# A change to a kernel

A Trainium2 kernel in Tile. Each change is traced through the code before it is run; then its result is given, and at the end why.

## The inputs

From the reference program:

~~~python
D_MODEL = 1024
BATCH = 1
SEQ = 1024
DEPTH = 2
F32 = jnp.float32
GDN_HEADS = 6
GDN_DK = 64
GDN_DV = 64
GDN_CONV = 5
GDN_CHUNK = 64
GDN_QK_W = GDN_HEADS * GDN_DK
GDN_W = GDN_HEADS * GDN_DV
GDN_QKV_W = 2 * GDN_QK_W + GDN_W
MLA_HEADS = 6
MLA_NOPE = 64
MLA_ROPE = 32
MLA_V = 64
MLA_Q_RANK = 192
MLA_KV_RANK = 128
MLA_QBLOCK = 128
ROPE_THETA = 10000.0
MLA_W = MLA_HEADS * MLA_V
RWKV_HEADS = 4
RWKV_HD = 64
RWKV_DECAY_LORA = 64
RWKV_ICLR_LORA = 64
RWKV_W = RWKV_HEADS * RWKV_HD
RWKV_SHIFT_W = 3 * RWKV_W + RWKV_DECAY_LORA + RWKV_ICLR_LORA
RWKV_LN_EPS = 64e-5
D_MIX = GDN_W + MLA_W + RWKV_W
NORM_EPS = 1e-6
N_IN = sum(width for _, width in IN_LAYOUT)
DEPTH_2 = 1
N_META = 16
D_CONV = D_MODEL
CONV_WIDTH = 31
HG_HEADS = 8
HG_DK = 128
HG_DV = D_MODEL // HG_HEADS
D_HK = HG_HEADS * HG_DK
D_HV = HG_HEADS * HG_DV
CHUNK = 64
EPS = 1e-6
SPLIT_SIZES = (D_CONV, D_CONV, D_CONV, D_HK, D_HK, D_HV, D_HV, D_MODEL, D_MODEL)
_first_inputs = second_inputs
def setup_inputs(seed=0):
    out = dict(first_inputs(seed))
    for name, value in second_inputs(seed + 1).items():
        if name != "x":
            out[name + "_2"] = value
    return out
def setup_inputs(seed=0):
    import zlib
    import numpy as np
    out = dict(_drawn_inputs(seed))
    spreads = {}
    factors = {'gdn_norm_g': 3.007,
     'mla_q_norm_g': 8.0,
     'mla_kv_norm_g': 8.0,
     'rwkv_k_k': 3.812,
     'rwkv_k_a': 3.398,
     'rwkv_ln_g': 4.195,
     'rwkv_ln_b': 3.82}
    for name, (base, spread) in spreads.items():
        noise = np.random.default_rng([zlib.crc32(name.encode()), seed]).standard_normal(out[name].shape)
        drawn = base * np.exp(spread * noise) if base else spread * noise
        out[name] = jnp.asarray(drawn.astype(out[name].dtype))
    for name, factor in factors.items():
        out[name] = (out[name] * factor).astype(out[name].dtype)
    return out
~~~

## The kernel

This version passes the check below. Parts that the changes do not touch are left out, as marked.

~~~python
import math
from contextlib import ExitStack
import numpy as np
import concourse.bacc as bacc
import concourse.bass as bass
import concourse.tile as tile
from concourse import mybir
from concourse._compat import with_exitstack
from concourse.bass_utils import run_bass_kernel_spmd
F32 = mybir.dt.float32
F32R = mybir.dt.float32r
I32 = mybir.dt.int32
# ... lines 13 to 15 left out
PSUM = bass.MemoryType.PSUM
DRAM = bass.MemoryType.DRAM
T = 1024
NST = 16
CH = 64
HALVES = [slice(0, 512), slice(512, 1024)]
def constants():
    cols, at = [], {}
# ... lines 24 to 27 left out
        at[name] = (sum(c.shape[1] for c in cols), a.shape[1])
# ... lines 29 to 31 left out
    gt = (i64[:, None] > i64[None, :]).astype(np.float32)
# ... lines 33 to 40 left out
    lt = gt.T
# ... lines 42 to 71 left out
class K:
# ... lines 73 to 75 left out
    def pool(self, name, bufs=1, **kw):
        return self.ctx.enter_context(self.tc.tile_pool(name=name, bufs=bufs, **kw))
    def c(self, name):
        a, n = CAT[name]
        return self.cst[:, a : a + n]
    def psum(self, ex, **banks):
        return [
            ex.enter_context(self.tc.tile_pool(name=self.name(nm), bufs=b, space=PSUM, reuse_waits="tile"))
            for nm, b in banks.items()
        ]
# ... lines 86 to 88 left out
def b3(ap, n):
    return ap.unsqueeze(2).broadcast_to([ap.shape[0], ap.shape[1], n])
def rsqrt_to(k, out, src, bias_eps, bias_ln="zero", scale=1.0):
    nc = k.nc
    nc.scalar.activation(out, src, AF.Ln, bias=k.c(bias_eps), scale=scale)
    nc.scalar.activation(out, out, AF.Exp, bias=k.c(bias_ln), scale=-0.5)
def gdn_prep(k, misc, prm, eg_dram):
# ... lines 96 to 119 left out
    ps = k.ps.tile([128, 512], F32, tag="mm", name=k.name("ps"))
# ... lines 121 to 127 left out
    gs = k.small.tile([128, 2, 96], F32, tag="gs", name=k.name("gs"))
    ex = k.small.tile([128, 3, 96], F32, tag="ex", name=k.name("ex"))
    pv = ps.rearrange("p (s f) -> p s f", f=32)
    for d in range(2):
        h = slice(d * 64, d * 64 + 64)
        for kind in range(2):
            o = 12 * kind + 6 * d
            src = pv[h, :, o : o + 6].rearrange("p s (h z) -> p h s z", z=2)
            if d:
                src = src[:, :, :, ::-1]
            nc.vector.tensor_copy(gs[h, kind, :].rearrange("p (h s z) -> p h s z", h=3, z=2), src)
    ps2 = k.ps.tile([128, 512], F32, tag="mm", name=k.name("ps"))
    for i, m in enumerate(("trif", "mseg", "bones")):
        nc.tensor.matmul(ps2[:, i * 96 : i * 96 + 96], lhsT=k.c(m), rhs=gs[:, 0, :], start=True, stop=True)
    nc.scalar.activation(ex.rearrange("p a b -> p (a b)"), ps2[:, :288], AF.Exp)
    return gs, ex
def conv5(k, eng, out, pad, w):
# ... lines 145 to 219 stand in the diff
                for z in range(2):
# ... lines 221 to 230 stand in the diff
        o = lan[p] if q < 2 else lan[p].rearrange("p r c -> p c r")
# ... lines 232 to 239 stand in the diff
        p = slice(q * 32, q * 32 + 32)
        i0 = (q % 2) * 32
        src = xl[p] if q < 2 else xl[p].rearrange("p r c -> p c r")
# ... lines 243 to 258 stand in the diff
        for j in range(16):
            nn = b * 16 + j
            c = slice(j * 32, j * 32 + 32)
            nc.tensor.matmul(ps[0:32, c], lhsT=w[32:64, nn, :], rhs=xt[32:64, nn, 32:64], start=True, stop=True)
            nc.tensor.matmul(ps[96:128, c], lhsT=w[64:96, nn, :], rhs=xt[64:96, nn, 0:32], start=True, stop=True, tile_position=(64, 96))
# ... lines 264 to 313 stand in the diff
            h = slice(d * 64, d * 64 + 64)
            c = s if d == 0 else 15 - s
            cc = slice((c % 8) * 64, (c % 8) * 64 + 64)
# ... lines 317 to 354 stand in the diff
    nc = k.nc
    nl = lan.shape[0]
    x = pool.tile([nl, 32, 32], F32, tag="xl", name=k.name("xl"))
    nc.gpsimd.memset(x, 0.0)
    nc.gpsimd.memset(x.rearrange("p r c -> p (r c)")[:, ::33], 1.0)
    eng.tensor_scalar(x[:, 1:, 0:1], lan[:, 1:, 0:1], -1.0, None, op0=ALU.mult)
    for j in range(1, 31):
        m = 31 - j
        eng.tensor_scalar(x[:, j + 1 :, j : j + 1], lan[:, j + 1 :, j : j + 1], -1.0, None, op0=ALU.mult)
        t = pool.tile([nl, 256], F32, tag="lt", name=k.name("lt"))[:, : m * j].rearrange("p (r c) -> p r c", c=j)
# ... lines 365 to 375 left out
def load_shifted(k, raw, prm, i, c0, tag, pool=None):
    nc, g = k.nc, k.g
    pad = g.tile([128, T + 2], F32, tag="t4", name=k.name("pad"))
# ... lines 379 to 384 left out
def rwkv_prep(k, raw_wdad, prm):
# ... lines 386 to 388 left out
    c0, hw0, ha0, hka, oka, hrk = pc[:, 0:7], pc[:, 7:11], pc[:, 11:15], pc[:, 15:17], pc[:, 17:19], None
# ... lines 390 to 398 left out
    for sl in HALVES:
        nc.scalar.activation(wa[0:64, sl], wa[0:64, sl], AF.Tanh)
    return dict(c0=c0, hw0=hw0, ha0=ha0, hka=hka, oka=oka, hrk=hr, wa=wa)
def rwkv_features(k, gi, raw, prm, P):
    nc, g = k.nc, k.g
    n = k.name
    gs = slice(gi, gi + 1)
# ... lines 406 to 409 left out
    for sl in HALVES:
        sq = g.tile([128, 512], F32, tag="sq", name=n("sq"))
        nc.scalar.activation(sq, k_[:, sl], AF.Square, scale=prm("k_k")[:, gs])
        ps = k.ps.tile([128, 512], F32, tag="mm", name=n("ps"))
        nc.tensor.matmul(ps, lhsT=k.c("bones"), rhs=sq, start=True, stop=True)
# ... lines 415 to 417 left out
    return dict(r=r_, k=k_, v=v_, kk=kk, kms=kms)
# ... lines 419 to 421 left out
    gs = slice(gi, gi + 1)
# ... lines 423 to 429 left out
    for sl in HALVES:
        ps = k.ps.tile([128, 512], F32, tag="mm", name=n("ps"))
        nc.tensor.matmul(ps, lhsT=w2a2[0:64, d, gi * 128 : gi * 128 + 128], rhs=P["wa"][0:64, sl], start=True, stop=True)
        nc.scalar.activation(lw[:, sl], ps, AF.Tanh, bias=P["hw0"][:, ix : ix + 1], scale=0.5)
        ps = k.ps.tile([128, 512], F32, tag="mm", name=n("ps"))
        nc.tensor.matmul(ps, lhsT=w2a2[64:128, d, gi * 128 : gi * 128 + 128], rhs=P["wa"][64:128, sl], start=True, stop=True)
# ... lines 436 to 442 left out
    cv = v3(cum)
# ... lines 444 to 447 left out
    for sl in HALVES:
# ... lines 449 to 473 left out
            ps = k.ps.tile([128, 512], F32, tag="mm", name=n("ps"))
# ... lines 475 to 481 left out
    lanx = g.tile([128, 32, 32], F32, tag="lan", name=n("lan"))
    lan = lanx[0:64]
# ... lines 484 to 489 left out
    xl = lane_inverse(k, nc.vector, g, lan)
# ... lines 491 to 495 left out
        ps = k.ps.tile([128, 512], F32, tag="mm", name=n("ps"))
        for j in range(4):
            nc.tensor.transpose(ps[:, j * 128 : j * 128 + 128], rkf[:, b * 4 + j], k.c("ident"))
        nc.scalar.activation(flat(vz[up, cs]), ps[up], AF.Copy)
        ps = k.ps.tile([128, 512], F32, tag="mm", name=n("ps"))
        for j in range(4):
            c = b * 4 + j
            nc.tensor.transpose(ps[0:64, j * 128 : j * 128 + 128], v_[:, c * 64 : c * 64 + 64], k.c("ident"))
        nc.scalar.activation(flat(vz[0:64, cs]), ps[0:64], AF.Copy)
        ps = k.ps.tile([128, 512], F32, tag="mm", name=n("ps"))
        for j in range(4):
            nc.tensor.transpose(ps[:, j * 128 : j * 128 + 128], kbf[:, b * 4 + j], k.c("ident"))
        nc.scalar.activation(flat(kbt[:, cs]), ps, AF.Copy)
    xt = ga
# ... lines 510 to 520 left out
        ns = slice(b * 16, b * 16 + 16)
        ps = k.ps.tile([128, 512], F32, tag="mm", name=n("ps"))
# ... lines 523 to 528 left out
        ps = k.ps.tile([128, 512], F32, tag="mm", name=n("ps"))
# ... lines 530 to 537 left out
        ps = k.ps.tile([128, 512], F32, tag="mm", name=n("ps"))
# ... lines 539 to 545 left out
            ps = k.ps.tile([128, 512], F32, tag="mm", name=n("ps"))
# ... lines 547 to 551 left out
            ps = k.ps.tile([128, 512], F32, tag="mm", name=n("ps"))
# ... lines 553 to 558 left out
        cc = slice((c % 8) * 64, (c % 8) * 64 + 64)
# ... lines 560 to 562 left out
                ps = k.ps.tile([128, 512], F32, tag="mm", name=n("psz"))
# ... lines 564 to 566 left out
            ps = k.ps.tile([128, 512], F32, tag="mm", name=n("psh"))
# ... lines 568 to 595 left out
    gs = slice(gi, gi + 1)
    bon, kms = F["v"], F["kms"]
    nc.vector.scalar_tensor_tensor(kms, kms, P["hrk"][:, gs], F["r"], op0=ALU.mult, op1=ALU.mult)
    for sl in HALVES:
        ps = k.ps.tile([128, 512], F32, tag="mm", name=n("ps"))
        nc.tensor.matmul(ps, lhsT=k.c("bones"), rhs=kms[:, sl], start=True, stop=True)
        nc.vector.tensor_tensor(bon[:, sl], ps, bon[:, sl], op=ALU.mult)
    for sl in HALVES:
        ps = k.ps.tile([128, 512], F32, tag="mm", name=n("ps"))
        nc.tensor.matmul(ps, lhsT=k.c("bones"), rhs=ys[:, sl], start=True, stop=True)
        nc.vector.scalar_tensor_tensor(ys[:, sl], ps, -1.0 / 64, ys[:, sl], op0=ALU.mult, op1=ALU.add)
        sq = g.tile([128, 512], F32, tag="sq", name=n("sq"))
        nc.scalar.activation(sq, ys[:, sl], AF.Square)
        ps = k.ps.tile([128, 512], F32, tag="mm", name=n("ps"))
        nc.tensor.matmul(ps, lhsT=k.c("bones"), rhs=sq, start=True, stop=True)
# ... lines 611 to 648 left out
def mla(k, raw, prm, wuq, wukv, cs_d, y_out):
    nc, g = k.nc, k.g
    n = k.name
    lo, hi = slice(0, 64), slice(64, 128)
# ... lines 653 to 662 left out
    for sl in HALVES:
# ... lines 664 to 666 left out
        split_hi_lo(k, kh[R, sl], kl[R, sl], kr[R], lo_eng="dve")
    for sl in HALVES:
        s0 = g.tile([128, 512], F32, tag="sq", name=n("sq"))
# ... lines 670 to 672 left out
        ps = k.mS.tile([128, 512], F32, tag="S", name=n("ps"))
        nc.tensor.matmul(ps, lhsT=k.c("ones"), rhs=s0, start=True, stop=False)
        nc.tensor.matmul(ps, lhsT=k.c("ones")[lo], rhs=s1[lo], start=False, stop=True)
# ... lines 676 to 678 left out
        s0 = g.tile([128, 512], F32, tag="sq", name=n("sq"))
        nc.scalar.activation(s0, ckv[:, sl], AF.Square)
        ps = k.mS.tile([128, 512], F32, tag="S", name=n("ps"))
        nc.tensor.matmul(ps, lhsT=k.c("ones"), rhs=s0, start=True, stop=True)
        rsqrt_to(k, s0, ps, "eps6", scale=1.0 / 128)
        nc.vector.scalar_tensor_tensor(ckv[:, sl], ckv[:, sl], prm("kvng"), s0, op0=ALU.mult, op1=ALU.mult)
    for hp in range(3):
# ... lines 686 to 694 left out
            ps = k.mT.tile([128, 512], F32, tag="T", name=n("ps"))
# ... lines 696 to 701 left out
        for z in range(2):
            zr = slice(z * 64, z * 64 + 64)
            for sl in HALVES:
                ps = k.mS.tile([128, 512], F32, tag="S", name=n("ps"))
# ... lines 706 to 712 left out
                ps = k.mS.tile([128, 512], F32, tag="S", name=n("ps"))
# ... lines 714 to 716 left out
            sums = g.tile([128, 8, 2], F32, tag="sums", name=n("sums"))
            for t in range(8):
                ts = slice(t * 128, t * 128 + 128)
                pss = [k.mS.tile([128, 512], F32, tag="S", name=n("pss")) for _ in range(2)]
# ... lines 721 to 730 left out
                if t % 4 == 0:
                    pso = k.mo.tile([128, 512], F32, tag="o", name=n("pso"))
                for b in range(2):
                    ps = k.mT.tile([128, 512], F32, tag="T", name=n("ps"))
                    pt = g.tile([128, 512], F32, tag="pt", name=n("pt"))
                    for j in range(4):
                        kt = b * 4 + j
                        nc.tensor.transpose(ps[:, j * 128 : j * 128 + 128], p[:, kt * 128 : kt * 128 + 128], k.c("ident"))
# ... lines 739 to 753 left out
        for b, sl in enumerate(HALVES):
            ps = k.mT.tile([128, 512], F32, tag="T", name=n("ps"))
            for j in range(4):
                nc.tensor.transpose(ps[:, j * 128 : j * 128 + 128], rr[:, b * 4 + j].rearrange("p h e -> p (h e)"), k.c("ident"))
            nc.vector.tensor_tensor(y[:, sl], y[:, sl], ps, op=ALU.mult)
        nc.sync.dma_start(y_out[hp], y)
def split_hi_lo(k, hi, lo, src, hi_eng="act", lo_eng="pool"):
    nc = k.nc
    if hi_eng == "act":
        nc.scalar.activation(hi, src, AF.Copy)
    else:
        nc.vector.tensor_copy(hi, src)
    e = nc.gpsimd if lo_eng == "pool" else nc.vector
    e.tensor_tensor(lo, src, hi.bitcast(F32), op=ALU.subtract)
# ... lines 768 to 791 stand in the diff
def rstd_rows(k, pool, x, ntile=8):
    nc = k.nc
    n = k.name
    ps = k.ps.tile([128, 512], F32, tag="mm", name=n("ps"))
    for i in range(8):
        sq = pool.tile([128, T], F32, tag="nsq", name=n("nsq"))
        nc.scalar.activation(sq, x[i], AF.Square)
# ... lines 799 to 802 left out
    r = pool.tile([128, 8], F32, tag="rstd", name=n("rstd"))
    e = pool.tile([128, 8], F32, tag="rexp", name=n("rexp"))
# ... lines 805 to 808 left out
def spread_rows(k, pool, r, hf):
    nc = k.nc
    n = k.name
    ps = k.ps.tile([128, 512], F32, tag="mm", name=n("ps"))
    for j in range(4):
        dg = pool.tile([128, 128], F32, tag="dg", name=n("dg"))
        nc.vector.tensor_scalar(dg, k.c("ident"), r[:, hf * 4 + j : hf * 4 + j + 1], None, op0=ALU.mult)
# ... lines 816 to 820 left out
    for hf, sl in enumerate(HALVES):
        ps = spread_rows(k, pool, r, hf)
        for i in range(8):
            t = pool.tile([128, 512], F32, tag="nt", name=k.name("nt"))
# ... lines 825 to 835 left out
def hgrn_head(k, h, w4, hh, hl, prm, lbp, out_d):
# ... lines 837 to 840 left out
    sg = g.tile([128, T], F32, tag="sg", name=n("sg"))
# ... lines 842 to 847 left out
    lb, omlb = lbp
# ... lines 849 to 855 left out
    vt = g.tile([128, 9, 128], F32, tag="vt", name=n("vt"))
# ... lines 857 to 864 left out
    for src, dst in ((vi, vt), (e, kt)):
        for bk in range(2):
            ps = k.ps.tile([128, 512], F32, tag="mm", name=n("ps"))
            for j in range(4):
                c = NM + (bk * 4 + j) * 128
                nc.tensor.transpose(ps[:, j * 128 : j * 128 + 128], src[:, c : c + 128], k.c("ident"))
# ... lines 871 to 983 left out
def second(k, x_in, prm_d, prm_at, fng, meta, w_in, w_conv, w_rec, w_out, cw, out):
    tc, nc = k.tc, k.nc
    n = k.name
    with ExitStack() as lx:
        pool = lambda nm, **kw: lx.enter_context(tc.tile_pool(name=n(nm), bufs=1, reuse_waits="tile", **kw))
# ... lines 989 to 991 left out
        pf = lambda nm: prm[:, prm_at[nm][0] : prm_at[nm][0] + prm_at[nm][1]]
# ... lines 993 to 999 left out
        m, e0, e1, lb, omlb = (lbt[:, i] for i in range(5))
# ... lines 1001 to 1009 left out
        with ExitStack() as hx:
            k.ps, k.pso, k.psd = k.psum(hx, ps=4, pso=2, psd=2)
            hp_ = hx.enter_context(tc.tile_pool(name=n("h2"), bufs=1, reuse_waits="tile"))
            hh = hp_.tile([128, 8, T2], F32R, name=n("hh"))
            hl = hp_.tile([128, 8, T2], F32R, name=n("hl"))
            with tc.tile_pool(name=n("nx2"), bufs=1, reuse_waits="tile") as nx:
# ... lines 1016 to 1040 left out
                nc.scalar.activation(mq, mt, AF.Square)
                ps = k.ps.tile([128, 512], F32, tag="mm", name=n("ps"))
                for i in range(8):
                    nc.tensor.matmul(ps[:, 0:NM], lhsT=k.c("ones"), rhs=mq[:, i], start=i == 0, stop=i == 7)
                rsqrt_to(k, mr, ps[:, 0:NM], "eps6", scale=1.0 / 1024)
                nc.vector.tensor_tensor(mt, mt, mr.unsqueeze(1).broadcast_to([128, 8, NM]), op=ALU.mult)
# ... lines 1047 to 1053 stand in the diff
                        nc.scalar.activation(st, ps, fn)
                        nc.sync.dma_start(dst[:, i * 512 : i * 512 + 512], st)
                    return evac
                with tc.tile_pool(name=n("hg"), bufs=1, reuse_waits="tile") as g:
                    k.g = Tagged(g, dict(ua=1, pad=2, co=2, cw=2, q=1, sg=1, f=1, vi=1, b=1, kk=1, vt=1, kt=1, e=1, qe=1, el=1, acc=1, d=2, o=1, S=2, sq=1))
                    for i in range(8):
# ... lines 1060 to 1063 left out
                        pad = k.g.tile([128, T2 + 14], F32, tag="pad", name=n("pad"))
# ... lines 1065 to 1076 left out
                    for i in range(2):
                        t = g.tile([128, NCK, 128], F32, name=n("attn"))
                        nc.gpsimd.memset(t, 0.0)
                        k.attn.append(t)
                    for h in range(8):
                        hgrn_head(k, h, [w_in[24 + 8 * a + h] for a in range(4)], hh, hl, pf, (lb, omlb), rd[h])
                    for i in range(8):
                        dense(k, w_in[16 + i], hh, hl, spill(sz[i], AF.Silu), P2)
                    for i in range(8):
                        dense(k, w_in[56 + i], hh, hl, spill(sm[i], AF.Sigmoid), P2)
                    for i in range(8):
# ... lines 1088 to 1094 stand in the diff
                for i in range(8):
                    hi = tp.tile([128, T], F32R, tag="hi", name=n("hi"))
                    lo = tp.tile([128, T], F32R, tag="lo", name=n("lo"))
                    src = get(i)
                    for sl in HALVES:
                        split_hi_lo(k, hi[:, sl], lo[:, sl], src[:, sl], lo_eng="pool" if i % 2 else "dve")
                    his.append(hi)
                    los.append(lo)
                return his, los
# ... lines 1104 to 1114 left out
            for hf, sl in enumerate(HALVES):
                ps = spread_rows(k, tp, r, hf)
                for i in range(8):
                    nc.vector.scalar_tensor_tensor(cs[i][:, sl], cs[i][:, sl], pf("lng")[:, i : i + 1], ps, op0=ALU.mult, op1=ALU.mult)
            def get(i):
                z = tp.tile([128, T], F32, tag="z", name=n("z"))
                nc.sync.dma_start(z, sz[i])
                nc.scalar.activation(cs[i], cs[i], AF.Silu, bias=pf("lnb")[:, i : i + 1])
# ... lines 1123 to 1135 stand in the diff
            for i in range(8):
                t = tp.tile([128, T], F32, tag="c", name=n("mg"))
                z = tp.tile([128, T], F32, tag="z", name=n("z"))
                nc.sync.dma_start(z, sm[i])
                dense8(w_conv[i], hl1, lambda j, sl, ps: nc.vector.tensor_tensor(t[:, sl], ps, z[:, sl], op=ALU.mult))
                mg.append(t)
# ... lines 1142 to 1146 left out
            for i in range(8):
                z = tp.tile([128, T], F32, tag="z", name=n("z"))
                nc.sync.dma_start(z, sr[i])
                def evac(j, sl, ps):
                    nc.vector.tensor_tensor(z[:, sl], ps, z[:, sl], op=ALU.mult)
                    nc.gpsimd.tensor_tensor(mg[i][:, sl], mg[i][:, sl], z[:, sl], op=ALU.add)
# ... lines 1153 to 1166 left out
def lay_prm2(inp):
    q = lambda x: inp[x + "_2"]
    out, at = [], {}
    for nm, v in (("ng", q("norm_g")[0]), ("cb", q("conv_b")[0]), ("lng", q("ln_g")[0]), ("lnb", q("ln_b")[0]),
                  ("lb0", q("lb_logits")[0]), ("lb1", q("lb_logits")[1]), ("gng", q("gnorm_g")[0]), ("fg", q("final_g")),
                  ("fng", inp["final_norm_g"])):
        at[nm] = (sum(c.shape[1] for c in out), 8)
        out.append(v.reshape(8, 128).T)
    return np.ascontiguousarray(np.concatenate(out, 1)), at
NT1 = 27
class Tagged:
    def __init__(self, pool, bufs):
# ... lines 1179 to 1185 stand in the diff
    q = lambda x: inp[x][L]
    out, at = [], {}
    def put(nm, a):
        a = np.asarray(a, np.float32)
        if a.shape[0] < 128:
            a = np.concatenate([a, np.zeros((128 - a.shape[0], a.shape[1]), np.float32)])
        at[nm] = (sum(c.shape[1] for c in out), a.shape[1])
        out.append(a)
# ... lines 1194 to 1234 left out
TI = dict(misc=0, gdn=1, wdad=10, rw=11, cq0=17, ckv=18, gate=19)
# ... lines 1236 to 1241 left out
def layer(k, L, x_in, x_out, prm_d, prm_at, w_in, w_out, wuq, wukv, cs, last_norm=None):
    tc, nc = k.tc, k.nc
    n = k.name
    with ExitStack() as lx:
        pool = lambda nm, **kw: lx.enter_context(tc.tile_pool(name=n(nm), bufs=1, reuse_waits="tile", **kw))
        lp = pool("lp")
        k.small = lp
        prm = lp.tile([128, prm_d.shape[1]], F32, tag="prm", name=n("prm"))
        nc.sync.dma_start(prm, prm_d)
        k.rm = lp.tile([128, T], F32, tag="rm", name=n("rm"))
        nc.sync.dma_start(k.rm, k.rm_d[0])
        pf = lambda nm: prm[:, prm_at[nm][0] : prm_at[nm][0] + prm_at[nm][1]]
        dp = pool("dp", space=DRAM)
        proj = [dp.tile([128, T], F32, name=n("proj")) for _ in range(NT1)]
# ... lines 1256 to 1262 stand in the diff
            with tc.tile_pool(name=n("nx"), bufs=1, reuse_waits="tile") as nx:
                tp = Tagged(nx, dict(x=8, nsq=2, rstd=1, rexp=1, dg=2, nt=4))
                xs = []
                for i in range(8):
                    t = tp.tile([128, T], F32, tag="x", name=n("x"))
                    nc.sync.dma_start(t, x_in[i])
                    xs.append(t)
# ... lines 1270 to 1283 stand in the diff
                    misc = rows.tile([128, T], F32, tag="misc", name=n("misc"))
                    nc.sync.dma_start(misc, proj[0])
                    gs, ex = gdn_prep(k, misc, pf, eg)
# ... lines 1287 to 1294 stand in the diff
        with ExitStack() as px:
            rps, rpo, k.mS, k.mT, k.mo = k.psum(px, rps=3, rpo=1, mS=2, mT=1, mo=1)
            rp, mp = (px.enter_context(tc.tile_pool(name=n(x), bufs=1, reuse_waits="tile")) for x in "rm")
            rt, mt = Tagged(rp, RWKV_BUFS), Tagged(mp, MLA_BUFS)
            k.g, k.ps, k.pso = rt, rps, rpo
            P = rwkv_prep(k, proj[TI["wdad"]], pf)
            w2a2 = pf("w2a2").rearrange("p (d c) -> p d c", d=2)
            for gi in range(2):
                F = rwkv_features(k, gi, [proj[TI["rw"] + 3 * gi + a] for a in range(3)], pf, P)
                yt = rt.tile([128, T], F32, tag="f4", name=n("ys"))
                for d in range(2):
                    rwkv_unit(k, gi, d, F, pf, P, w2a2, yt)
                rwkv_finish(k, gi, F, pf, P, yt, ys[6 + gi])
            k.g = mt
# ... lines 1309 to 1315 stand in the diff
                y = k.wp.tile([128, T], F32, tag="y", name=n("y"))
                sg = k.wp.tile([128, T], F32, tag="sg", name=n("sg"))
                nc.sync.dma_start(y, ys[i])
                nc.sync.dma_start(sg, proj[TI["gate"] + i])
                nc.vector.tensor_tensor(y, y, sg, op=ALU.mult)
                for sl in HALVES:
                    split_hi_lo(k, mh[:, i, sl], ml[:, i, sl], y[:, sl], lo_eng="pool" if i % 2 else "dve")
            for i in range(8):
                x = k.wp.tile([128, T], F32, tag="x", name=n("x"))
                nc.sync.dma_start(x, x_in[i])
                def evac(hf, sl, ps):
                    nc.vector.tensor_tensor(x[:, sl], x[:, sl], ps, op=ALU.add)
                    if hf == 1:
                        nc.sync.dma_start(x_out[i], x)
                dense(k, w_out[i], mh, ml, evac)
@with_exitstack
def hybrid_kernel(ctx, tc, A, at1, at2, out):
# ... lines 1333 to 1344 left out
    with tc.tile_pool(name="rows0", bufs=1, reuse_waits="tile") as rows:
# ... lines 1346 to 1389 left out
~~~

## The check

Each version is built for the chip and then run in the instruction-level simulator with its race detector on. The run must end, and the outputs must be finite and agree with the reference within bounds. A version can fail by a data race, a semaphore race, a deadlock, NaN or inf, wrong values, a read of memory that it has not written, or a refusal by the build. The simulator fills memory that was never written with NaN and refuses most reads of bytes that still belong to an earlier tile. Tile gives a tile its slot at its first write; tiles of one tag take their slots in the order in which the code first writes them, while other ready work may be reordered; a deadlock over slots is found when the kernel is built.

## Change 1, to the kernel above

~~~diff
--- before.py
+++ after.py
@@ -145,75 +145,81 @@
     eng.tensor_scalar(out, pad[:, 0:T], w[:, 0:1], None, op0=ALU.mult)
     for j in range(1, 5):
         eng.scalar_tensor_tensor(out, pad[:, j : j + T], w[:, j : j + 1], out, op0=ALU.mult, op1=ALU.add)
-def gdn_unit(k, hp, raw, prm, gs, ex, eg_dram, y_out):
+def halves_of(g, name):
+    t = [g.tile([128, 16, CH], F32, tag="b4", name=name) for _ in range(2)]
+    def view(lo, n=1):
+        v = t[lo // 16][:, lo % 16 : lo % 16 + n]
+        return v if n > 1 else v[:, 0]
+    return view
+def gdn_front(k, hp, raw, prm, gs, ex, eg_dram):
     nc, g = k.nc, k.g
     n = k.name
-    kq = g.tile([128, 2, 2, T], F32, tag="kq", name=n("kq"))
-    v2 = g.tile([128, 2, T], F32, tag="b8", name=n("v2"))
-    conv = {}
-    for i, nm in enumerate("qkv"):
+    k2, q2 = (g.tile([128, 2, T], F32, tag="b8", name=n(x)) for x in ("k2", "q2"))
+    def conv(i, dst):
         pad = g.tile([128, T + 4], F32, tag="pad", name=n("pad"))
         nc.gpsimd.memset(pad[:, 0:2], 0.0)
         nc.gpsimd.memset(pad[:, T + 2 : T + 4], 0.0)
         nc.sync.dma_start(pad[:, 2 : T + 2], raw[i])
-        c = v2[:, 0, :] if nm == "v" else g.tile([128, T], F32, tag="cv", name=n("cv"))
         w = prm("cw")[:, (hp * 3 + i) * 5 : (hp * 3 + i) * 5 + 5]
-        conv5(k, nc.vector, c, pad, w)
-        for hf in range(2):
-            sl = slice(hf * 512, hf * 512 + 512)
-            nc.scalar.activation(c[:, sl], c[:, sl], AF.Silu)
-        conv[nm] = c
-    for i, nm in enumerate("kq"):
-        c = conv[nm]
-        for hf in range(2):
-            sl = slice(hf * 512, hf * 512 + 512)
-            sq = g.tile([128, 512], F32, tag="sq", name=n("sq"))
-            nc.scalar.activation(sq, c[:, sl], AF.Square)
+        conv5(k, nc.vector, dst, pad, w)
+        nc.scalar.activation(dst, dst, AF.Silu)
+    conv(1, k2[:, 0])
+    conv(0, q2[:, 0])
+    sqs = [g.tile([128, T + 4], F32, tag="pad", name=n("sq"))[:, :T] for _ in range(2)]
+    for c, sq, lb in ((k2, sqs[0], "zero"), (q2, sqs[1], "lnq")):
+        nc.scalar.activation(sq, c[:, 0], AF.Square)
+        for sl in HALVES:
             ps = k.ps.tile([128, 512], F32, tag="mm", name=n("ps"))
-            nc.tensor.matmul(ps, lhsT=k.c("bones"), rhs=sq, start=True, stop=True)
-            rsqrt_to(k, sq, ps, "eps6", "lnq" if nm == "q" else "zero")
-            nc.vector.tensor_tensor(kq[:, i, 0, sl], c[:, sl], sq, op=ALU.mult)
-        nc.sync.dma_start(kq[0:64, i, 1, :], kq[64:128, i, 0, :])
-        nc.sync.dma_start(kq[64:128, i, 1, :], kq[0:64, i, 0, :])
-    nc.sync.dma_start(v2[0:64, 1, :], v2[64:128, 0, :])
-    nc.sync.dma_start(v2[64:128, 1, :], v2[0:64, 0, :])
-    def stacked(src):
-        f = g.tile([128, NST, 2, CH], F32, tag="b8", name=n("f2"))
-        nc.vector.tensor_copy(f[:, :, 0, :], src[:, 0, :].rearrange("p (c i) -> p c i", i=CH))
-        nc.vector.tensor_copy(f[:, :, 1, :], src[:, 1, :].rearrange("p (c i) -> p c i", i=CH)[:, ::-1, :])
-        return f.rearrange("p s a i -> p s (a i)")
-    kf = stacked(kq[:, 0])
-    vf = stacked(v2)
+            nc.tensor.matmul(ps, lhsT=k.c("bones"), rhs=sq[:, sl], start=True, stop=True)
+            nc.scalar.activation(sq[:, sl], ps, AF.Ln, bias=k.c("eps6"))
+    for c, sq, lb in ((k2, sqs[0], "zero"), (q2, sqs[1], "lnq")):
+        nc.scalar.activation(sq, sq, AF.Exp, bias=k.c(lb), scale=-0.5)
+        nc.vector.tensor_tensor(c[:, 0], c[:, 0], sq, op=ALU.mult)
+        nc.sync.dma_start(c[0:64, 1, :], c[64:128, 0, :])
+        nc.sync.dma_start(c[64:128, 1, :], c[0:64, 0, :])
+    cv = g.tile([128, T + 4], F32, tag="pad", name=n("cv"))[:, :T]
+    conv(2, cv)
     gam, kdf, ge = (ex[:, i, hp * 32 : hp * 32 + 32] for i in range(3))
     gv, beta = (gs[:, i, hp * 32 : hp * 32 + 32] for i in range(2))
-    gk = g.tile([128, 32, CH], F32, tag="b8", name=n("gk"))
-    kd = g.tile([128, 32, CH], F32, tag="b8", name=n("kd"))
-    vt = g.tile([128, 32, CH], F32, tag="b8", name=n("vt"))
-    for src, which in ((kf, 0), (vf, 1)):
+    kdb = k.small.tile([128, 32], F32, tag="kdb", name=n("kdb"), bufs=2)
+    nc.gpsimd.tensor_tensor(kdb, kdf, beta, op=ALU.mult)
+    def transposed(f, evac):
+        fl = f.rearrange("p s a i -> p s (a i)")
         for b in range(4):
             ps = k.ps.tile([128, 512], F32, tag="mm", name=n("ps"))
             for j in range(4):
-                nc.tensor.transpose(ps[:, j * 128 : j * 128 + 128], src[:, b * 4 + j, :], k.c("ident"))
-            pv = ps.rearrange("p (n d) -> p n d", d=CH)
-            ns = slice(b * 8, b * 8 + 8)
-            if which == 0:
-                nc.vector.tensor_tensor(gk[:, ns], pv, b3(gam[:, ns], CH), op=ALU.mult)
-                nc.vector.tensor_tensor(kd[:, ns], pv, b3(kdf[:, ns], CH), op=ALU.mult)
-            else:
-                nc.scalar.activation(vt[:, ns], pv, AF.Copy)
-    pt = g.tile([128, 32, CH], F32, tag="b8", name=n("pt"))
+                nc.tensor.transpose(ps[:, j * 128 : j * 128 + 128], fl[:, b * 4 + j, :], k.c("ident"))
+            evac(b * 8, ps.rearrange("p (n d) -> p n d", d=CH))
+    ch = lambda ap: ap.rearrange("p (c i) -> p c i", i=CH)
+    kf = g.tile([128, NST, 2, CH], F32, tag="b8", name=n("kf"))
+    nc.vector.tensor_copy(kf[:, :, 0, :], ch(k2[:, 0]))
+    nc.gpsimd.tensor_copy(kf[:, :, 1, :], ch(k2[:, 1])[:, ::-1, :])
+    gk, kd = halves_of(g, n("gk")), halves_of(g, n("kd"))
+    def evac_k(i, pv):
+        nc.vector.tensor_tensor(gk(i, 8), pv, b3(gam[:, i : i + 8], CH), op=ALU.mult)
+        nc.vector.tensor_tensor(kd(i, 8), pv, b3(kdb[:, i : i + 8], CH), op=ALU.mult)
+    transposed(kf, evac_k)
+    vf = g.tile([128, NST, 2, CH], F32, tag="b8", name=n("vf"))
+    nc.vector.tensor_copy(vf[:, :, 0, :], ch(cv))
+    nc.sync.dma_start(vf[0:64, ::-1, 1, :], ch(cv[64:128]))
+    nc.sync.dma_start(vf[64:128, ::-1, 1, :], ch(cv[0:64]))
+    vt = halves_of(g, n("vt"))
+    transposed(vf, lambda i, pv: nc.scalar.activation(vt(i, 8), pv, AF.Copy))
+    pt = halves_of(g, n("pt"))
     am = g.tile([128, 32, CH], F32, tag="b8", name=n("am"))
     tri = k.c("tri").unsqueeze(1).broadcast_to([128, 8, CH])
     nmk = k.c("nmask").unsqueeze(1).broadcast_to([128, 8, CH])
-    kqv = kq.rearrange("p a z (c i) -> p a z c i", i=CH)
+    kv, qv = (x.rearrange("p z (c i) -> p z c i", i=CH) for x in (k2, q2))
     for b in range(4):
         ns = slice(b * 8, b * 8 + 8)
+        pb = pt(b * 8, 8)
         gt = g.tile([128, 8, CH], F32, tag="gt", name=n("gt"))
         nc.gpsimd.tensor_tensor(gt, tri, b3(gv[:, ns], CH), op=ALU.mult)
         ps = k.ps.tile([128, 512], F32, tag="mm", name=n("ps"))
         nc.tensor.matmul(ps, lhsT=k.c("mseg"), rhs=gt.rearrange("p n i -> p (n i)"), start=True, stop=True)
-        nc.scalar.activation(pt[:, ns], ps.rearrange("p (n i) -> p n i", i=CH), AF.Exp)
-        for a, dst in ((0, am), (1, pt)):
+        nc.scalar.activation(pb, ps.rearrange("p (n i) -> p n i", i=CH), AF.Exp)
+        nc.gpsimd.tensor_tensor(pb, pb, b3(beta[:, ns], CH), op=ALU.mult)
+        for x, dst in ((kv, am[:, ns]), (qv, pb)):
             ps = k.ps.tile([128, 512], F32, tag="mm", name=n("ps"))
             for j in range(4):
                 s = b * 4 + j
@@ -221,10 +227,9 @@
                     for d, c in ((0, s), (1, 15 - s)):
                         h = slice(d * 64, d * 64 + 64)
                         o = (j * 2 + z) * 64
-                        nc.tensor.matmul(ps[h, o : o + 64], lhsT=kqv[h, 0, z, c], rhs=kqv[h, a, z, c], start=True, stop=True)
-            nc.vector.tensor_tensor(dst[:, ns], ps.rearrange("p (n i) -> p n i", i=CH), pt[:, ns], op=ALU.mult)
-        nc.gpsimd.tensor_tensor(pt[:, ns], pt[:, ns], nmk, op=ALU.mult)
-        nc.gpsimd.tensor_tensor(am[:, ns], am[:, ns], b3(beta[:, ns], CH), op=ALU.mult)
+                        nc.tensor.matmul(ps[h, o : o + 64], lhsT=kv[h, z, c], rhs=x[h, z, c], start=True, stop=True)
+            nc.vector.tensor_tensor(dst, ps.rearrange("p (n i) -> p n i", i=CH), pb, op=ALU.mult)
+        nc.gpsimd.tensor_tensor(pb, pb, nmk, op=ALU.mult)
     lan = g.tile([128, 32, 32], F32, tag="lan", name=n("lan"))
     for q in range(4):
         p = slice(q * 32, q * 32 + 32)
@@ -232,8 +237,7 @@
         i0 = (q % 2) * 32
         nc.vector.transpose(o, am[p].rearrange("p n i -> p i n")[:, i0 : i0 + 32, :])
     xl = lane_inverse(k, nc.vector, g, lan)
-    xt = g.tile([128, 32, CH], F32, tag="b8", name=n("xt"))
-    xn = g.tile([128, 32, 32], F32, tag="xn", name=n("xn"))
+    xt = am
     nc.gpsimd.memset(xt[32:64, :, 0:32], 0.0)
     nc.gpsimd.memset(xt[64:96, :, 32:64], 0.0)
     for q in range(4):
@@ -243,16 +247,16 @@
         nc.vector.transpose(xt[p].rearrange("p n i -> p i n")[:, i0 : i0 + 32, :], src)
         if q in (0, 3):
             src = xl[p].rearrange("p r c -> p c r") if q == 0 else xl[p]
-            nc.vector.transpose(xn[p].rearrange("p n c -> p c n"), src)
-    w = g.tile([128, 32, 32], F32, tag="lan", name=n("w"))
+            nc.vector.transpose(lan[p].rearrange("p n c -> p c n"), src)
+    w = lan
     for b in range(2):
         ns = slice(b * 16, b * 16 + 16)
         ps = k.ps.tile([128, 512], F32, tag="mm", name=n("ps"))
         for j in range(16):
             nn = b * 16 + j
             c = slice(j * 32, j * 32 + 32)
-            nc.tensor.matmul(ps[32:64, c], lhsT=am[0:32, nn, 32:64], rhs=xn[0:32, nn, :], start=True, stop=True)
-            nc.tensor.matmul(ps[64:96, c], lhsT=am[96:128, nn, 0:32], rhs=xn[96:128, nn, :], start=True, stop=True, tile_position=(96, 64))
+            nc.tensor.matmul(ps[32:64, c], lhsT=am[0:32, nn, 32:64], rhs=lan[0:32, nn, :], start=True, stop=True)
+            nc.tensor.matmul(ps[64:96, c], lhsT=am[96:128, nn, 0:32], rhs=lan[96:128, nn, :], start=True, stop=True, tile_position=(96, 64))
         for p in (slice(32, 64), slice(64, 96)):
             nc.scalar.activation(w[p, ns], ps[p].rearrange("p (n c) -> p n c", c=32), AF.Copy, scale=-1.0)
         ps = k.ps.tile([128, 512], F32, tag="mm", name=n("ps"))
@@ -264,50 +268,56 @@
         pv = ps.rearrange("p (n c) -> p n c", c=32)
         nc.scalar.activation(xt[0:32, ns, 32:64], pv[0:32], AF.Copy)
         nc.scalar.activation(xt[96:128, ns, 0:32], pv[96:128], AF.Copy)
-    u0 = g.tile([128, 32, CH], F32, tag="b8", name=n("u0"))
-    wt = g.tile([128, 32, CH], F32, tag="b8", name=n("wt"))
     for b in range(4):
-        ns = slice(b * 8, b * 8 + 8)
         for which in range(2):
             ps = k.ps.tile([128, 512], F32, tag="mm", name=n("ps"))
             for j in range(8):
                 nn = b * 8 + j
                 for d in range(2):
                     h = slice(d * 64, d * 64 + 64)
-                    l, r = (xt, vt) if which == 0 else (gk, xt)
-                    nc.tensor.matmul(ps[h, j * 64 : j * 64 + 64], lhsT=l[h, nn, :], rhs=r[h, nn, :], start=True, stop=True)
+                    l, r = (xt[h, nn, :], vt(nn)[h]) if which == 0 else (gk(nn)[h], xt[h, nn, :])
+                    nc.tensor.matmul(ps[h, j * 64 : j * 64 + 64], lhsT=l, rhs=r, start=True, stop=True)
             pv = ps.rearrange("p (n d) -> p n d", d=CH)
-            if which == 0:
-                nc.vector.tensor_tensor(u0[:, ns], pv, b3(beta[:, ns], CH), op=ALU.mult)
-            else:
-                nc.scalar.activation(wt[:, ns], pv, AF.Copy)
-    qg = g.tile([128, 2, T], F32, tag="b8", name=n("qg"))
-    for d in range(2):
-        for z in range(2):
+            nc.scalar.activation((vt, gk)[which](b * 8, 8), pv, AF.Copy)
+    for z in range(2):
+        e = g.tile([128, T + 4], F32, tag="pad", name=n("eg"))[:, :T]
+        for d in range(2):
             row = d * 6 + hp * 2 + (z if d == 0 else 1 - z)
-            nc.sync.dma_start(qg[d * 64 : d * 64 + 64, z, :], eg_dram[row, :].partition_broadcast(64))
-    for z in range(2):
-        for hf in range(2):
-            sl = slice(hf * 512, hf * 512 + 512)
-            nc.vector.tensor_tensor(qg[:, z, sl], qg[:, z, sl], kq[:, 1, z, sl], op=ALU.mult)
-    os_ = g.tile([128, T], F32, tag="cv", name=n("os"))
+            nc.sync.dma_start(e[d * 64 : d * 64 + 64], eg_dram[row, :].partition_broadcast(64))
+        nc.vector.tensor_tensor(q2[:, z], q2[:, z], e, op=ALU.mult)
+    return dict(u0=vt, wt=gk, kd=kd, pt=pt, qg=q2, ge=ge)
+def gdn_scan(k, F, prm, y_out):
+    nc, g = k.nc, k.g
+    n = k.name
+    u0, wt, kd, pt, qg, ge = (F[x] for x in ("u0", "wt", "kd", "pt", "qg", "ge"))
+    os_ = g.tile([128, T + 4], F32, tag="pad", name=n("os"))[:, :T]
     S = None
     for s in range(NST):
-        nu = g.tile([128, 2, CH], F32, tag="nu", name=n("nu"), bufs=2)
+        nu = g.tile([128, 2, CH], F32, tag="nu", name=n("nu"))
         if S is None:
+            nc.vector.tensor_scalar(nu, u0(0, 2), -1.0, None, op0=ALU.mult)
+        else:
+            sg = g.tile([128, 2, CH], F32, tag="sg", name=n("sg"))
             for z in range(2):
-                nc.vector.tensor_scalar(nu[:, z], u0[:, z], -1.0, None, op0=ALU.mult)
-        else:
-            psw = k.ps.tile([128, 512], F32, tag="mm", name=n("psw"))
+                nc.gpsimd.tensor_scalar(sg[:, z], S[:, z], ge[:, 2 * s + z : 2 * s + z + 1], None, op0=ALU.mult)
+            psw = k.pss.tile([128, 512], F32, tag="sc", name=n("psw"))
             for z in range(2):
                 for d in range(2):
                     h = slice(d * 64, d * 64 + 64)
-                    nc.tensor.matmul(psw[h, z * 64 : z * 64 + 64], lhsT=wt[h, 2 * s + z, :], rhs=S[h, z, :], start=True, stop=True)
+                    nc.tensor.matmul(psw[h, z * 64 : z * 64 + 64], lhsT=wt(2 * s + z)[h], rhs=S[h, z, :], start=True, stop=True)
+            nc.vector.tensor_tensor(nu, psw[:, 0:128].rearrange("p (z e) -> p z e", e=CH), u0(2 * s, 2), op=ALU.subtract)
+        if s < 15:
+            pss = k.pss.tile([128, 512], F32, tag="sc", name=n("pss"))
             for z in range(2):
-                nc.vector.scalar_tensor_tensor(
-                    nu[:, z], psw[:, z * 64 : z * 64 + 64], beta[:, 2 * s + z : 2 * s + z + 1], u0[:, 2 * s + z],
-                    op0=ALU.mult, op1=ALU.subtract,
-                )
+                for d in range(2):
+                    h = slice(d * 64, d * 64 + 64)
+                    nc.tensor.matmul(pss[h, z * 64 : z * 64 + 64], lhsT=kd(2 * s + z)[h], rhs=nu[h, z, :], start=True, stop=True)
+            S2 = g.tile([128, 2, CH], F32, tag="S", name=n("S"))
+            pv = pss[:, 0:128].rearrange("p (z e) -> p z e", e=CH)
+            if S is None:
+                nc.vector.tensor_scalar(S2, pv, -1.0, None, op0=ALU.mult)
+            else:
+                nc.vector.tensor_tensor(S2, sg, pv, op=ALU.subtract)
         if s % 8 == 0:
             pso = [k.pso.tile([128, 512], F32, tag="o", name=n("pso")) for _ in range(2)]
         for d in range(2):
@@ -317,38 +327,28 @@
             for z in range(2):
                 hd = z if d == 0 else 1 - z
                 oh = slice(hd * 64, hd * 64 + 64)
-                nc.tensor.matmul(pso[d][oh, cc], lhsT=nu[h, z, :], rhs=pt[h, 2 * s + z, :], start=True, stop=S is None)
+                nc.tensor.matmul(pso[d][oh, cc], lhsT=nu[h, z, :], rhs=pt(2 * s + z)[h], start=True, stop=S is None)
                 if S is not None:
                     nc.tensor.matmul(pso[d][oh, cc], lhsT=S[h, z, :], rhs=qg[h, z, c * 64 : c * 64 + 64], start=False, stop=True)
         if s < 15:
-            pss = k.ps.tile([128, 512], F32, tag="mm", name=n("pss"))
-            for z in range(2):
-                for d in range(2):
-                    h = slice(d * 64, d * 64 + 64)
-                    nc.tensor.matmul(pss[h, z * 64 : z * 64 + 64], lhsT=kd[h, 2 * s + z, :], rhs=nu[h, z, :], start=True, stop=True)
-            S2 = g.tile([128, 2, CH], F32, tag="S", name=n("S"), bufs=2)
-            for z in range(2):
-                if S is None:
-                    nc.vector.tensor_scalar(S2[:, z], pss[:, z * 64 : z * 64 + 64], -1.0, None, op0=ALU.mult)
+            S = S2
+        if s % 8 == 7:
+            for d in range(2):
+                sl = HALVES[s // 8 if d == 0 else 1 - s // 8]
+                if s < 8:
+                    nc.scalar.activation(os_[:, sl], pso[d], AF.Copy)
                 else:
-                    nc.vector.scalar_tensor_tensor(
-                        S2[:, z], S[:, z], ge[:, 2 * s + z : 2 * s + z + 1], pss[:, z * 64 : z * 64 + 64],
-                        op0=ALU.mult, op1=ALU.subtract,
-                    )
-            S = S2
-        if s == 7:
-            nc.scalar.activation(os_[:, 0:512], pso[0], AF.Copy)
-            nc.scalar.activation(os_[:, 512:], pso[1], AF.Copy)
-        if s == 15:
-            nc.vector.tensor_tensor(os_[:, 512:], os_[:, 512:], pso[0], op=ALU.add)
-            nc.vector.tensor_tensor(os_[:, 0:512], os_[:, 0:512], pso[1], op=ALU.add)
-    for hf in range(2):
-        sl = slice(hf * 512, hf * 512 + 512)
-        sq = g.tile([128, 512], F32, tag="sq", name=n("sq"))
+                    nc.vector.tensor_tensor(os_[:, sl], os_[:, sl], pso[d], op=ALU.add)
+    sqs = []
+    for sl in HALVES:
+        sq = g.tile([128, 512], F32, tag="fs", name=n("sq"))
         nc.scalar.activation(sq, os_[:, sl], AF.Square)
-        ps = k.ps.tile([128, 512], F32, tag="mm", name=n("ps"))
+        ps = k.pss.tile([128, 512], F32, tag="sc", name=n("ps"))
         nc.tensor.matmul(ps, lhsT=k.c("bones"), rhs=sq, start=True, stop=True)
-        rsqrt_to(k, sq, ps, "eps6", scale=1.0 / 64)
+        nc.scalar.activation(sq, ps, AF.Ln, bias=k.c("eps6"), scale=1.0 / 64)
+        sqs.append(sq)
+    for sl, sq in zip(HALVES, sqs):
+        nc.scalar.activation(sq, sq, AF.Exp, bias=k.c("zero"), scale=-0.5)
         nc.vector.scalar_tensor_tensor(os_[:, sl], os_[:, sl], prm("gng"), sq, op0=ALU.mult, op1=ALU.mult)
     nc.sync.dma_start(y_out, os_)
 def lane_inverse(k, eng, pool, lan):
@@ -768,24 +768,25 @@
 def load_weight(k, wsrc):
     nc, wp = k.nc, k.wp
     n = k.name
-    wr = wp.tile([128, 8, 128], F32, tag="wr", name=n("wr"))
-    wh = wp.tile([128, 8, 128], F32R, tag="wh", name=n("wh"))
-    wl = wp.tile([128, 8, 128], F32R, tag="wl", name=n("wl"))
-    nc.sync.dma_start(wr, wsrc)
-    split_hi_lo(k, wh, wl, wr)
-    return wh, wl
-def product(k, ps, wh, wl, xh, xl, sl, first=True, last=True):
+    his, los = [], []
+    for c in range(2):
+        wr, wh, wl = (wp.tile([128, 4, 128], dt, tag=t, name=n(t)) for t, dt in (("wr", F32), ("wh", F32R), ("wl", F32R)))
+        nc.sync.dma_start(wr, wsrc[:, c * 4 : c * 4 + 4])
+        split_hi_lo(k, wh, wl, wr)
+        his.append(wh)
+        los.append(wl)
+    return (lambda i: his[i // 4][:, i % 4]), (lambda i: los[i // 4][:, i % 4])
+def product(k, ps, w, x, sl):
     nc = k.nc
     for i in range(8):
-        for a, b in ((wh, xh), (wh, xl), (wl, xh)):
-            nc.tensor.matmul(
-                ps, lhsT=a[:, i, :], rhs=b[:, i, sl],
-                start=first and i == 0 and a is wh and b is xh, stop=last and i == 7 and a is wl)
+        for a, b in ((0, 0), (0, 1), (1, 0)):
+            nc.tensor.matmul(ps, lhsT=w[a](i), rhs=x[b](i)[:, sl], start=i == 0 and a == b, stop=i == 7 and a == 1)
 def dense(k, wsrc, xh, xl, evac, pieces=HALVES):
-    wh, wl = load_weight(k, wsrc)
+    w = load_weight(k, wsrc)
+    x = (lambda i: xh[:, i]), (lambda i: xl[:, i])
     for hf, sl in enumerate(pieces):
         ps = k.psd.tile([128, 512], F32, tag="d", name=k.name("psd"))[:, : sl.stop - sl.start]
-        product(k, ps, wh, wl, xh, xl, sl)
+        product(k, ps, w, x, sl)
         evac(hf, sl, ps)
 def col_sums(k, x, ps, first=True):
     pass
@@ -1047,7 +1048,7 @@
                 nc.vector.tensor_tensor(mt, mt, b3(pf("ng"), NM), op=ALU.mult)
                 split_hi_lo(k, hh[:, :, 0:NM], hl[:, :, 0:NM], mt, lo_eng="dve")
             with tc.tile_pool(name=n("w2"), bufs=1, reuse_waits="tile") as wpool:
-                k.wp = Tagged(wpool, dict(wr=1, wh=2, wl=2, st=2))
+                k.wp = Tagged(wpool, dict(wr=1, wh=3, wl=3, st=2))
                 def spill(dst, fn):
                     def evac(i, sl, ps):
                         st = k.wp.tile([128, 512], F32, tag="st", name=n("st"))
@@ -1088,7 +1089,7 @@
                         dense(k, w_in[64 + i], hh, hl, spill(sr[i], AF.Sigmoid), P2)
         with tc.tile_pool(name=n("fin"), bufs=1, reuse_waits="tile") as g, ExitStack() as px:
             k.ps, k.psd = k.psum(px, ps=4, psd=3)
-            k.wp = Tagged(g, dict(wr=1, wh=2, wl=2, c=8, z=2, nsq=1, rstd=2, rexp=2, dg=2, hi=8, lo=8, nt=2))
+            k.wp = Tagged(g, dict(wr=2, wh=4, wl=4, c=8, z=2, nsq=1, rstd=2, rexp=2, dg=2, hi=8, lo=8, nt=2))
             tp = k.wp
             def split_all(get):
                 his, los = [], []
@@ -1123,13 +1124,11 @@
                 nc.vector.tensor_tensor(cs[i], cs[i], z, op=ALU.mult)
                 return cs[i]
             def dense8(wt, hl_, evac):
-                his, los = hl_
-                wh, wl = load_weight(k, wt)
+                w = load_weight(k, wt)
+                x = tuple((lambda i, t=t: t[i]) for t in hl_)
                 for hf, sl in enumerate(HALVES):
                     ps = k.psd.tile([128, 512], F32, tag="d", name=n("psd"))
-                    for i in range(8):
-                        for a, b in ((wh, his), (wh, los), (wl, his)):
-                            nc.tensor.matmul(ps, lhsT=a[:, i, :], rhs=b[i][:, sl], start=i == 0 and a is wh and b is his, stop=i == 7 and a is wl)
+                    product(k, ps, w, x, sl)
                     evac(hf, sl, ps)
             hl1 = split_all(get)
             mg = []
@@ -1179,7 +1178,7 @@
         self.pool, self.bufs = pool, bufs
     def tile(self, shape, dt, tag, name, bufs=None):
         return self.pool.tile(shape, dt, tag=tag, name=name, bufs=bufs or self.bufs[tag])
-GDN_BUFS = dict(b8=7, kq=1, pad=1, cv=2, sq=1, gt=1, lan=1, xn=1, xl=1, lt=1)
+GDN_BUFS = dict(b8=4, b4=13, pad=3, fs=1, gt=1, lan=1, xl=1, lt=1, nu=2, sg=2, S=2)
 RWKV_BUFS = dict(f4=6, sq=1, t4=3, ec=1, rk=2, kb=1, ga=1, gb=2, kbt=1, vz=2, zwt=1, av=1, lan=1, xl=1, lt=1, H=2, ht=2, wa=1)
 MLA_BUFS = dict(mc=1, cq0=1, ckv=1, wa=1, wb=1, wk=1, sq=1, rt=1, v=1, y=1, qf=1, qh=1, ql=1, kh=1, kl=1, sums=2, m=4, p=2, pt=3, rs=2)
 def lay_prm1(inp, L):
@@ -1256,7 +1255,7 @@
         ys = [dp.tile([128, T], F32, name=n("yd")) for _ in range(8)]
         eg = dp.tile([12, T], F32, name=n("eg"))
         with ExitStack() as hx:
-            k.ps, k.pso, k.psd = k.psum(hx, ps=4, pso=2, psd=2)
+            k.ps, k.pss, k.pso, k.psd = k.psum(hx, ps=2, pss=2, pso=2, psd=2)
             hp_ = hx.enter_context(tc.tile_pool(name=n("h"), bufs=1, reuse_waits="tile"))
             hh = hp_.tile([128, 8, T], F32R, name=n("hh"))
             hl = hp_.tile([128, 8, T], F32R, name=n("hl"))
@@ -1270,14 +1269,14 @@
                 norm_split(k, tp, xs, pf("ng"), hh, hl)
             with ExitStack() as gx:
                 wpool = gx.enter_context(tc.tile_pool(name=n("w"), bufs=1, reuse_waits="tile"))
-                k.wp = Tagged(wpool, dict(wr=1, wh=2, wl=2, st=2))
+                k.wp = Tagged(wpool, dict(wr=1, wh=3, wl=3, st=2))
                 def proj_tile(i, fn=AF.Copy):
                     def evac(hf, sl, ps):
                         st = k.wp.tile([128, 512], F32, tag="st", name=n("st"))
                         nc.scalar.activation(st, ps, fn)
                         nc.sync.dma_start(proj[i][:, sl], st)
                     dense(k, w_in[i], hh, hl, evac)
-                for i in range(0, 10):
+                for i in range(0, 4):
                     proj_tile(i)
                 with tc.tile_pool(name=n("rows"), bufs=1, reuse_waits="tile") as rows:
                     k.rows = rows
@@ -1287,8 +1286,11 @@
                 with tc.tile_pool(name=n("g"), bufs=1, reuse_waits="tile") as g:
                     k.g = Tagged(g, GDN_BUFS)
                     for hp in range(3):
-                        gdn_unit(k, hp, [proj[1 + 3 * hp + a] for a in range(3)], pf, gs, ex, eg, ys[hp])
-                    for i in range(10, 19):
+                        F = gdn_front(k, hp, [proj[1 + 3 * hp + a] for a in range(3)], pf, gs, ex, eg)
+                        gdn_scan(k, F, pf, ys[hp])
+                        for i in range(4 + 3 * hp, 7 + 3 * hp):
+                            proj_tile(i)
+                    for i in range(13, 19):
                         proj_tile(i)
                     for i in range(19, 27):
                         proj_tile(i, AF.Silu)
@@ -1309,7 +1311,7 @@
             mla(k, [proj[0], proj[TI["cq0"]], proj[TI["ckv"]]], pf, wuq, wukv, cs, ys[3:6])
         with tc.tile_pool(name=n("o"), bufs=1, reuse_waits="tile") as g, ExitStack() as px:
             (k.psd,) = k.psum(px, psd=2)
-            k.wp = Tagged(g, dict(wr=2, wh=2, wl=2, y=2, sg=2, x=2))
+            k.wp = Tagged(g, dict(wr=2, wh=4, wl=4, y=2, sg=2, x=2))
             mh = g.tile([128, 8, T], F32R, name=n("mh"))
             ml = g.tile([128, 8, T], F32R, name=n("ml"))
             for i in range(8):
~~~

### Trace

1. The hunks, in order.
- `gdn_unit` becomes `gdn_front`: `k2`, `q2`, `kf`, `vf`, `am` on tag `b8`; `gk`, `kd`, `vt`, `pt` as two `b4` tiles each; `sq`, `cv`, `eg` move to tag `pad`; new `kdb`.
- Score matmuls read `kv`/`qv`; `beta` is folded into `pb`.
- `xt = am`, `w = lan`; `xn` goes into `lan`.
- `u0`, `wt` overwrite `vt`, `gk`; `qg` overwrites `q2`.
- `gdn_scan`: new PSUM pool `pss` (tag `sc`), new `sg`, the tail on tag `fs`, with all Ln before all Exp.
- `load_weight` in two halves; `product` rewritten; `wr/wh/wl` counts change in four pools.
- `GDN_BUFS`: `b8=4, b4=13, pad=3, fs=1`.
- `layer`: banks `ps=2, pss=2, pso=2, psd=2`; `proj_tile` interleaved with the heads.

2. PSUM. 2+2+2+2 = 8 tiles of [128,512] fp32, 2 KiB per partition each; the Trainium skill, "PSUM — Partial Sum Buffer", gives 8 banks of 2 KiB per partition. The total fits exactly. `gdn_prep` holds `ps` and `ps2`, two slots of two. In the scan `psw` is last read by the `nu` subtract and `pss` by the `S2` subtract, so tag `sc` turns over every step.

3. SBUF for pool `g`, per partition. Before: b8 56, kq 16, pad 4, cv 8, sq 2, gt 2, lan 4, xn 4, xl 4, lt 1, nu 1, S 1 = about 103 KiB. After: b8 32, b4 13×4 = 52, pad 3×4112 B ≈ 12, fs 2, gt 2, lan 4, xl 4, lt 1, nu/sg/S 3 = about 112 KiB. Pool `w`: before wr 4, wh 8, wl 8, st 4 = 24; after 2+6+6+4 = 18. Net growth is about 3 KiB. `lp` holds `prm`, whose width is set in lines left out, so the total cannot be formed.

4. Tag `pad`, 3 slots, in write order: P1 (k), P2 (q), `sqs[0]`, `sqs[1]`, `cv`, P3 (v), e0, e1, `os_`. Does any tile need a slot that only a later step frees? `sqs[1]` is fourth and takes P1's slot, free after `conv5` for k. In `conv(2, cv)` the memset of P3 comes before the write of `cv`: P3 takes P2's slot, `cv` takes that of `sqs[0]`, freed by `tensor_tensor(c[:, 0], c[:, 0], sq)`, which needs neither. e0, e1, `os_` wait on `sqs[1]`, P3 and `cv`, whose last readers are the multiply, `conv5` and the `vf` fills. No cycle here.

5. Tag `b8`, 4 slots: `k2`, `q2`, `kf`, `vf`, `am`. `am` is fifth and needs `kf`'s slot. `kf` is released after its 16 transposes, which need only `ps` slots drained by `evac_k` into `b4` tiles. `b4` takes 8 per head out of 13. For hp=1, `k2` waits on a slot from hp=0, and `k2`, `vf`, `am` of hp=0 are all last read inside `gdn_front`. Closed.

6. `xt = am`. Do the memsets destroy data still needed? They clear `xt[32:64, :, 0:32]` and `xt[64:96, :, 32:64]`. The diagonal blocks (q=1: columns 32:64, q=2: columns 0:32) were already moved to `lan`. The off-diagonal reads are `am[0:32, nn, 32:64]` and `am[96:128, nn, 0:32]`; these are overwritten only by `xt[0:32, ns, 32:64]` and `xt[96:128, ns, 0:32]` for the same `ns`, after the matmuls of that `b`. b=1 reads n 16..31, untouched by b=0.

7. `w = lan`. The old `xn` occupies `lan[0:32]` and `lan[96:128]`; `w` is written at `32:64` and `64:96`. The partitions are disjoint, and `lane_inverse` has read `lan` before `xl` exists, which the transposes into `lan` need.

8. In-place `vt`/`gk`: block b reads `vt(nn)` for nn = 8b..8b+7, then writes `vt(8b, 8)`. `view(24, 8)` is `t[1][:, 8:16]`, `u0(30, 2)` is `t[1][:, 14:16]`; all inside 16. The matmul reads precede the copy through `ps`.

9. Arithmetic. `pb` = exp·β; `am` = KK·`pb` as before; `pt` gains β, `kdb` gains β, while `nu` = psw − u0 loses it. `nu`, `pt` and `kd` are contracted over the partitions, where β sits, so each product carries β once. `S2 = sg − pv` equals the old `S·ge − pss`. `S = S2` stays after the `pso` matmuls, so they read the old state. s=7 copies `HALVES[0]`, `HALVES[1]` for d=0,1; s=15 adds them swapped, matching the old lines. New GpSimd operands (`kdb`, `pb`, `sg`, `kf`) are all SBUF.

10. `vf[0:64, ::-1, 1, :]` is a DMA destination with a negative chunk step, runs of 256 B, each element named once, and partitions from dim 0 only. Values match the old `stacked(v2)`. Whether a negative step is accepted for DMA, the Trainium skill does not say; this stays an open chance of refusal.

11. `product`: `start` at i=0, (0,0); `stop` at i=7, (1,0), the last matmul. Both halves of `wh`/`wl` must be live over all pieces: 2 slots needed, 3 or 4 given. With `wr=1`, half c=1 waits for the split of c=0, which needs only a `wh`/`wl` slot freed by an earlier `dense`. `proj` order: hp=0 reads 1..3 (from `range(0, 4)`), hp=1 reads 4..6, hp=2 reads 7..9, each written after the previous scan; 10..12 follow hp=2, then 13..26.

12. Tag `fs`, `fs=1`. The tail of `gdn_scan`, first loop:
`sq = g.tile([128, 512], F32, tag="fs", name=n("sq"))`, with no `bufs` argument, so `Tagged.tile` uses `self.bufs["fs"]` = 1.
- Half 0: sqA takes the one slot at `activation(sq, os_[:, sl], AF.Square)`, then matmul, then Ln into sqA, then `sqs.append(sq)`.
- Half 1: sqB's Square needs a slot. sqA is still read in the second loop by `AF.Exp` and by `scalar_tensor_tensor(os_[:, sl], ..., sq)`.

13. Is that a cycle? In written order, yes: sqB's Square precedes the Exp that leads to sqA's release, on the same engine. But the Exp on sqA depends only on Ln of sqA and the constant `zero`; the multiply depends on that Exp, `os_[:, 0:512]` and `gng`. sqB's Square reads `os_[:, 512:]`. Neither instruction rewrites data that half 1 produces, neither is a first write of an `fs` tile, and Tile may reorder other ready work. The one remaining edge would be the write to `os_` half 0 against the later-half read by sqB's Square: the slices `HALVES[0]` and `HALVES[1]` are disjoint bytes. The order Ln A, Exp A, multiply A, Square B is therefore admissible, and the slot frees. The cost includes an extra table switch. The `sc` tile of half 1 is first written after Square B and holds nothing earlier.

14. Weighing. No certain fault was found. The riskiest new access is sqB's first write on the single `fs` slot; it closes on `scalar_tensor_tensor(os_[:, sl], os_[:, sl], prm("gng"), sq, ...)` for half 0, which depends on nothing of half 1. If dependencies on `os_` were kept per whole tile, this would deadlock at build. Next come the reversed DMA into `vf` and the 3 KiB of growth, both possible refusals. The forecast is a pass.

Verdict before the run: it passes the check (chance of passing: 66 in 100).

### Result

The version passed the check.

## Why change 1 passed

A near version failed with a data race:

~~~text
PsumBankConflict: PSUM bank conflict (core 0): PE WRITE(pso_244_1444) and the earlier PE WRITE(pso_244_1444) both use PSUM bank 5, partitions 64-95, and nothing orders them: the earlier instruction is PE instruction #1040 and engine PE is only synchronized with PE instructions through #986. PSUM collision: two Tensor Engine matmuls from different row tiles (stationary operands at SBUF partitions 0 and 64, tiling mode 64x64) write the same PSUM bank quadrant (partitions 64-127 and 64-127) without ordering. The PE array runs different row tiles of one tiling mode concurrently; on trn2 this is NRT error 1004 (PSUM_COLLISION) at 4 or more fp32 columns per matmul and silently wrong sums at 1-2 co [cut]
~~~

From that version to this one:

~~~diff
--- before.py
+++ after.py
@@ -319,26 +319,25 @@
             else:
                 nc.vector.tensor_tensor(S2, sg, pv, op=ALU.subtract)
-        if s % 4 == 0:
-            pso = k.pso.tile([128, 2, 256], F32, tag="o", name=n("pso"))
+        if s % 8 == 0:
+            pso = [k.pso.tile([128, 512], F32, tag="o", name=n("pso")) for _ in range(2)]
         for d in range(2):
             h = slice(d * 64, d * 64 + 64)
             c = s if d == 0 else 15 - s
-            cc = slice((c % 4) * 64, (c % 4) * 64 + 64)
+            cc = slice((c % 8) * 64, (c % 8) * 64 + 64)
             for z in range(2):
                 hd = z if d == 0 else 1 - z
                 oh = slice(hd * 64, hd * 64 + 64)
-                nc.tensor.matmul(pso[oh, d, cc], lhsT=nu[h, z, :], rhs=pt(2 * s + z)[h], start=True, stop=S is None)
+                nc.tensor.matmul(pso[d][oh, cc], lhsT=nu[h, z, :], rhs=pt(2 * s + z)[h], start=True, stop=S is None)
                 if S is not None:
-                    nc.tensor.matmul(pso[oh, d, cc], lhsT=S[h, z, :], rhs=qg[h, z, c * 64 : c * 64 + 64], start=False, stop=True)
+                    nc.tensor.matmul(pso[d][oh, cc], lhsT=S[h, z, :], rhs=qg[h, z, c * 64 : c * 64 + 64], start=False, stop=True)
         if s < 15:
             S = S2
-        if s % 4 == 3:
+        if s % 8 == 7:
             for d in range(2):
-                c0 = (s // 4 if d == 0 else 3 - s // 4) * 256
-                sl = slice(c0, c0 + 256)
+                sl = HALVES[s // 8 if d == 0 else 1 - s // 8]
                 if s < 8:
-                    nc.scalar.activation(os_[:, sl], pso[:, d], AF.Copy)
+                    nc.scalar.activation(os_[:, sl], pso[d], AF.Copy)
                 else:
-                    nc.vector.tensor_tensor(os_[:, sl], os_[:, sl], pso[:, d], op=ALU.add)
+                    nc.vector.tensor_tensor(os_[:, sl], os_[:, sl], pso[d], op=ALU.add)
     sqs = []
     for sl in HALVES:
@@ -1257,5 +1256,5 @@
         eg = dp.tile([12, T], F32, name=n("eg"))
         with ExitStack() as hx:
-            k.ps, k.pss, k.pso, k.psd = k.psum(hx, ps=3, pss=2, pso=1, psd=2)
+            k.ps, k.pss, k.pso, k.psd = k.psum(hx, ps=2, pss=2, pso=2, psd=2)
             hp_ = hx.enter_context(tc.tile_pool(name=n("h"), bufs=1, reuse_waits="tile"))
             hh = hp_.tile([128, 8, T], F32R, name=n("hh"))
~~~

The near version's message names the hazard: two TensorE writes from different row tiles into one PSUM bank and quadrant, unordered. The Trainium skill, "PSUM — Partial Sum Buffer", states the same rule.

In `gdn_scan` the output matmuls take their stationary operands from `h = slice(d * 64, d * 64 + 64)`, so d=0 and d=1 are two row tiles. The output partitions follow the head, `hd = z if d == 0 else 1 - z`, so both row tiles write partitions 0-63 and 64-127.

The near version held both directions in `k.pso.tile([128, 2, 256], F32, ...)`: 512 fp32, one bank. `pso[oh, d, cc]` parted them by column only. The reported pair is likely d=0, z=1 followed by d=1, z=0, both on partitions 64-127.

This version keeps the passing kernel's `pso = [k.pso.tile([128, 512], F32, tag="o", name=n("pso")) for _ in range(2)]` and writes `pso[d][oh, cc]`, one bank per row tile. `ps=2, pss=2, pso=2, psd=2` pays for it with eight banks.

The moved `psw` and `pss` matmuls share a bank across d, but write `psw[h, ...]` and `pss[h, ...]`, so each row tile stays in its own quadrants. No chip run is shown.

The trace in hindsight. The trace never examined the row-tile hazard: step 2 only counted banks, and step 9 read `pso` for values alone, missing that `pso[d]` gives each direction its own bank. Steps 4 to 13 carried the forecast. One line is false: step 4's list, given as write order, puts `cv` before P3, while the memsets of P3 in `conv(2, cv)` come first; the step then assigns the slots in the right order, so its conclusion stands. Step 13's extra table switch is shown by nothing printed. The other steps hold, recounted. The result settles the `fs=1` doubt of steps 12 and 13 (no deadlock at build), the reversed DMA into `vf` of step 10 (accepted by build and simulator; on the chip not run) and the SBUF total of step 3, which rested on left-out lines. Step 7's closing remark on `lane_inverse` also rested on its unprinted lines.

To carry over. When a change reshuffles PSUM banks around matmuls whose stationary operands start at partitions 0 and 64, list for each matmul its row tile, tiling mode, bank and output partitions, and check that two row tiles of one tiling mode never write the same bank and quadrant unordered; separate columns do not part them.
